# A change to a kernel

A Trainium2 kernel in Tile. Each change is traced through the code before it is run; then its result is given, and at the end why.

## The inputs

From the reference program:

~~~python
D_MODEL = 1024
BATCH = 1
SEQ = 256
DEPTH = 2
HEAD_DIM = 64
MOBA_HEADS = D_MODEL // (2 * HEAD_DIM)
NSA_HEADS = D_MODEL // (2 * HEAD_DIM)
NSA_KV_GROUPS = 2
NSA_HPG = NSA_HEADS // NSA_KV_GROUPS
MOBA_BLOCK = 256
MOBA_TOPK = 3
CMP_LEN = 32
CMP_STRIDE = 16
SLC_BLOCK = 64
SLC_TOPN = 16
WINDOW = 512
Q_CHUNK = 128
RMS_EPS = 1e-6
NEG = -1e9
FORCE_BONUS = 1e4
MOBA_W = MOBA_HEADS * HEAD_DIM
NSA_W = NSA_HEADS * HEAD_DIM
KV_W = NSA_KV_GROUPS * HEAD_DIM
SPLITS = [MOBA_W] * 4 + [NSA_W] + [KV_W] * 6 + [3 * NSA_HEADS] + [NSA_W]
D_IN = sum(SPLITS)
kernel_name = "hybrid_moba_nsa_sandwich_adaln"
_drawn_inputs = setup_inputs
def setup_inputs(seed: int = 0) -> dict:
    key = jax.random.key(seed)
    ks = jax.random.split(key, 16)
    L, D, dh = DEPTH, D_MODEL, HEAD_DIM
    nrm = lambda k, shape, s: jax.random.normal(k, shape, jnp.float32) * s
    return {
        "x": nrm(ks[0], (BATCH, SEQ, D), 1.0),
        "c": nrm(ks[1], (BATCH, D), 1.0),
        "w_ada": nrm(ks[2], (L, D, 3 * D), D ** -0.5),
        "b_ada": nrm(ks[3], (L, 3 * D), 0.01),
        "g_pre": 1.0 + nrm(ks[4], (L, D), 0.1),
        "g_post": 1.0 + nrm(ks[5], (L, D), 0.1),
        "w_in": nrm(ks[6], (L, D, D_IN), D ** -0.5),
        "w_out": nrm(ks[7], (L, D, D), D ** -0.5),
        "pe_k": nrm(ks[8], (L, CMP_LEN, dh), 0.1),
        "pe_v": nrm(ks[9], (L, CMP_LEN, dh), 0.1),
        "w_ck1": nrm(ks[10], (L, CMP_LEN * dh, dh), (CMP_LEN * dh) ** -0.5),
        "w_ck2": nrm(ks[11], (L, dh, dh), dh ** -0.5),
        "w_cv1": nrm(ks[12], (L, CMP_LEN * dh, dh), (CMP_LEN * dh) ** -0.5),
        "w_cv2": nrm(ks[13], (L, dh, dh), dh ** -0.5),
    }
def setup_inputs(seed=0):
    import zlib
    import numpy as np
    out = dict(_drawn_inputs(seed))
    spreads = {}
    factors = {'b_ada': 3.149, 'pe_k': 8.0}
    for name, (base, spread) in spreads.items():
        noise = np.random.default_rng([zlib.crc32(name.encode()), seed]).standard_normal(out[name].shape)
        drawn = base * np.exp(spread * noise) if base else spread * noise
        out[name] = __import__('jax').numpy.asarray(drawn.astype(out[name].dtype))
    for name, factor in factors.items():
        out[name] = (out[name] * factor).astype(out[name].dtype)
    return out
~~~

## The kernel

This version passes the check below. Parts that the changes do not touch are left out, as marked.

~~~python
import numpy as np
import concourse.bacc as bacc
import concourse.bass as bass
import concourse.tile as tile
from concourse import mybir
from concourse.bass_utils import run_bass_kernel_spmd
from concourse.masks import make_identity
F32 = mybir.dt.float32
F32R = mybir.dt.float32r
BF16 = mybir.dt.bfloat16
AF = mybir.ActivationFunctionType
OP = mybir.AluOpType
AX = mybir.AxisListType
PSUM = bass.MemoryType.PSUM
P = 128
S = 256
D = 1024
NT = S // P
KK = D // P
HD = 64
NH = 8
NG = 2
NBLK = 4
T_PAD = 16
# ... lines 25 to 28 left out
SLOPES = [2.0 ** (-(h + 1)) for h in range(NH)]
O_QM, O_KM, O_VM, O_ZM = 0, 512, 1024, 1536
O_QN = 2048
O_KC, O_VC, O_KS, O_VS, O_KW, O_VW = 2560, 2688, 2816, 2944, 3072, 3200
O_GL = 3328
O_ZN = 3352
D_IN = 3864
UNIT = 1024
STAGES = [(0, 1), (1, 1), (2, 2), (4, 2), (6, 2)]
HIGH_ENGINE = (1, 2, 2, 1, 1)
# ... lines 39 to 51 stand in the diff
    def __init__(self, tc, ins, out):
        self.tc = tc
        self.nc = tc.nc
        self.I = ins
        self.out = out
        self.depth = ins["w_ada"].shape[0]
# ... lines 58 to 64 stand in the diff
        self.n += 1
        return f"{base}_{self.n}"
    def tl(self, pool, shape, tag, dtype=F32, bufs=None):
        kw = {} if bufs is None else {"bufs": bufs}
        return pool.tile(shape, dtype, name=self.nm(tag), tag=tag, **kw)
    def constants(self):
        nc = self.nc
        cp = self.cp
        self.ident = cp.tile([P, P], F32, name="ident")
        make_identity(nc, self.ident)
        self.ones = cp.tile([P, 32], F32, name="ones")
        nc.vector.memset(self.ones, 1.0)
# ... lines 77 to 99 left out
        for qt in range(NT):
# ... lines 101 to 130 left out
        pc = self.tl(self.ps, [P, 512], "tr", bufs=2)
# ... lines 132 to 139 left out
    def load_mod_rows(self, l):
        self.rows = self.tl(self.mp, [40, P], "modrows")
        for n, a, b in (("b_ada", 0, 24), ("g_pre", 24, 32), ("g_post", 32, 40)):
            self.nc.sync.dma_start(self.rows[a:b, :],
                                   self.I[n][l].rearrange("(k p) -> k p", p=P))
    def mod_rows(self, bank=("tr", 2)):
        nc = self.nc
        pt = self.tl(self.ps, [P, 512], bank[0], bufs=bank[1])
        nc.tensor.transpose(pt[:, :40], self.rows, self.ident[:40, :40])
        mc = self.tl(self.mp, [P, 40], "modb", bufs=2)
        nc.vector.tensor_copy(mc, pt[:, :40])
        nc.vector.tensor_scalar_add(mc[:, 8:16], mc[:, 8:16], 1.0)
        self.mb = mc
        self.mod = self.tl(self.mp, [P, 24], "mod", bufs=2)
    def ada_loads(self, l, spec, slots=None):
        wv = self.I["w_ada"][l].rearrange("(k p) c -> p k c", p=P)
        nk = UNIT // (spec[0][2] * P)
        units = []
        for u in range(KK // nk):
            for part, k0, n in spec:
                if slots:
                    raw = slots[len(units)].rearrange("p (k c) -> p k c", k=nk)
                else:
                    raw = self.tl(self.rp, [P, nk, n * P], "raw")
                c0 = part * D + k0 * P
                self.nc.sync.dma_start(raw, wv[:, u * nk:(u + 1) * nk, c0:c0 + n * P])
                units.append(raw)
        return units
    def ada_on_pe(self, pm, spec, i, raw, done=0):
        n = spec[0][2]
        nk = UNIT // (n * P)
        turns = 4 // (n * len(spec))
        first = done // len(spec) * nk
        u, part = divmod(i, len(spec))
        for j in range(nk):
            k = u * nk + j
            for c in range(n):
                r = part * n + c if turns == 1 else part + 2 * (k % 2)
                self.nc.tensor.matmul(pm[32 * r:32 * r + 32, :P], self.csz[:, k, :],
                                      raw[:, j, c * P:(c + 1) * P],
                                      start=first <= k < first + turns,
                                      stop=k >= KK - turns and not done)
    def ada_on_dve(self, spec, units):
        nc = self.nc
        w = spec[0][2] * P
        nk = UNIT // w
        acc = self.tl(self.wp, [P, 512], "acc", bufs=2)
        for i, raw in enumerate(units):
            out = acc[:, (i % len(spec)) * w:(i % len(spec) + 1) * w]
            for j in range(nk):
                k = (i // len(spec)) * nk + j
                if k == 0:
                    nc.vector.tensor_scalar_mul(out, raw[:, j], self.cs[:, k:k + 1])
                else:
                    nc.vector.scalar_tensor_tensor(
                        out=out, in0=raw[:, j], scalar=self.cs[:, k:k + 1], in1=out,
                        op0=OP.mult, op1=OP.add)
        return acc
    def ada_sum(self, pm, acc, start=True):
        for j in range(4):
# ... lines 200 to 213 stand in the diff
        m = self.mod.rearrange("p (a k) -> p a k", k=KK)[box]
        at = lambda c: cols[:, c:c + parts * n].rearrange("p (a k) -> p a k", k=n)
        nc.vector.tensor_add(m, at(0), self.mb[:, :24].rearrange("p (a k) -> p a k", k=KK)[box])
        if n * parts < 4:
            nc.vector.tensor_add(m, m, at(2))
        for part, k0, n in spec:
            if part:
                c = part * 8 + k0
# ... lines 222 to 236 stand in the diff
            self.nc.tensor.matmul(pw[:, :P], self.ident, self.ident, start=True, stop=True)
    def gate_rows(self):
        nc = self.nc
        pt = self.tl(self.ps, [P, 512], "tr", bufs=2)
        nc.tensor.transpose(pt[:KK, :P], self.mod[:, 16:24], self.ident)
        row = self.tl(self.mp, [KK, P], "grow")
        nc.scalar.copy(row, pt[:KK, :P])
        dr = self.dp.tile([KK, P], F32, name=self.nm("gdram"), tag="gdram")
        nc.sync.dma_start(dr, row)
        G = self.tl(self.mp, [P, D], "modG")
        nc.sync.dma_start(G, dr.rearrange("k p -> (k p)").unsqueeze(0).broadcast_to([P, D]))
        return G
# ... lines 249 to 257 left out
    def xhat_square(self, t, pool, tag):
        h = self.tl(pool, [P, D], tag)
        ssq = self.tl(self.sp, [P, 2], "ssq")
        for half in range(2):
            cs = slice(half * 512, (half + 1) * 512)
            self.square(h[:, cs], self.x[t][:, cs], ssq[:, half:half + 1])
        return h, ssq
# ... lines 265 to 269 left out
    def hnorm(self, t):
# ... lines 271 to 274 left out
        ts = slice(t * P, (t + 1) * P)
# ... lines 276 to 293 left out
        raw = self.tl(self.rp, [P, UNIT], "raw")
# ... lines 295 to 301 left out
    def split_hi(self, unit, tags=None, eng=None):
        raw, nk, n = unit
        hi = self.tl(self.mp if tags else self.hp, [P, UNIT], tags[0] if tags else "hi", F32R)
# ... lines 305 to 309 left out
    def split_lo(self, unit, hi, tags=None):
        raw, nk, n = unit
        lo = self.tl(self.mp if tags else self.hp, [P, UNIT], tags[1] if tags else "lo", F32R)
# ... lines 313 to 315 left out
    def split(self, unit, tags=None):
        return self.split_lo(unit, self.split_hi(unit, tags), tags)
    def load_split(self, pieces, nk, n, tags=None):
        return self.split(self.load(pieces, nk, n), tags)
    def weights(self, w, cols, tags=()):
        n = sum(b - a for a, b in cols)
        step = UNIT // n
        wv = w.rearrange("(k p) c -> p k c", p=P)
        parts = []
        for k0 in range(0, KK, step):
            nk = min(step, KK - k0)
            hv, lv = self.load_split([wv[:, k0:k0 + nk, a:b] for a, b in cols], nk, n,
                                     tags[k0 // step] if k0 // step < len(tags) else None)
            parts += [(hv[:, j], lv[:, j]) for j in range(nk)]
        return parts
    def mm3(self, out, aH, aL, bH, bL, first, last):
        nc = self.nc
        nc.tensor.matmul(out, aL, bH, start=first, stop=False)
        nc.tensor.matmul(out, aH, bL, start=False, stop=False)
        nc.tensor.matmul(out, aH, bH, start=False, stop=last)
    def tok_mm(self, t, parts, evac):
        n = parts[0][0].shape[-1]
        pj = self.tl(self.ps, [P, 512], "pj", bufs=3)
        ts = slice(t * P, (t + 1) * P)
        for k in range(KK):
# ... lines 341 to 360 stand in the diff
        for i, n in enumerate(("pe_k", "pe_v")):
            nc.sync.dma_start(pe[16 * i:16 * i + 16, :],
                              self.I[n][l].rearrange("(m r) d -> m (r d)", r=2))
        ppe = self.tl(self.ps, [P, 512], "tr", bufs=2)
        nc.tensor.transpose(ppe[:, :32], pe, self.ident[:32, :32])
        R = self.cmpR = self.tl(self.mp, [P, 2, 8, 34], "cmpR")
        for i in range(2):
            src = pj[:, i * S:(i + 1) * S].rearrange("p (a m r) -> p a m r", m=8, r=2)
            for g in range(NG):
                for r in range(2):
                    o = R[r * HD:(r + 1) * HD, i, :, g * 16:(g + 1) * 16].rearrange("p m a -> p a m")
                    s = src[g * HD:(g + 1) * HD, :, :, r]
                    if (g + r) % 2:
                        nc.scalar.copy(o, s)
                    else:
# ... lines 376 to 382 stand in the diff
        w1v = []
        for n in ("w_ck1", "w_cv1"):
# ... lines 385 to 391 stand in the diff
        ph = self.tl(self.ps, [P, 512], "sc", bufs=2)
        for m in range(16):
            for i in range(2):
                nc.tensor.matmul(ph[i * HD:(i + 1) * HD, :33], w1v[i][:, m, :],
                                 R[:, i, m % 8, m // 8:m // 8 + 33],
                                 start=(m == 0), stop=(m == 15))
        hid = self.tl(sp, [P, 32], "hid", bufs=1)
        pb = self.tl(sp, [P, 1], "pbias", bufs=1)
        nc.vector.tensor_copy(pb, ph[:, 32:33])
        nc.vector.tensor_scalar_add(hid, ph[:, :32], pb)
        u = self.tl(sp, [P, 32], "gu", bufs=1)
        nc.vector.tensor_mul(u, hid, hid)
        nc.vector.tensor_scalar(u, u, 0.044715, 1.0, op0=OP.mult, op1=OP.add)
        nc.vector.tensor_mul(u, u, hid)
        nc.scalar.activation(u, u, AF.Tanh, scale=0.7978845608028654)
# ... lines 407 to 415 stand in the diff
        nc.vector.tensor_copy(self.kbd[0:HD, :, 0:16],
                              pk[0:HD, :32].rearrange("p (g t) -> p g t", g=NG))
        nc.vector.tensor_copy(self.kbd[HD:P, :, 16:32],
                              pk[HD:P, :32].rearrange("p (g t) -> p g t", g=NG))
# ... lines 420 to 442 stand in the diff
        nc.vector.tensor_reduce(mx, s, axis=AX.X, op=OP.max)
        nc.vector.tensor_tensor(s, s, mx.unsqueeze(2).broadcast_to([P, n, T_PAD]), op=OP.subtract)
        nc.scalar.activation(sv, sv, AF.Exp)
        sm = self.tl(self.sp, [P, n], "csm", bufs=1)
        nc.vector.tensor_reduce(sm, s, axis=AX.X, op=OP.add)
        nc.vector.reciprocal(sm, sm)
        nc.vector.tensor_mul(sm, sm, self.valid.rearrange("p q h -> p (q h)"))
        nc.vector.tensor_mul(sm.rearrange("p (q h) -> p q h", q=NT),
# ... lines 451 to 456 stand in the diff
                                sv[:, qt * P:(qt + 1) * P], self.ident)
        self.pct = self.tl(self.mp, [P, S], "pct")
        nc.scalar.copy(self.pct, pt[:, :S])
    def softmax(self, sc, h, spans, w):
        nc = self.nc
        n = len(spans)
        s = self.tl(self.wp, [P, 512], "S")
        mn = self.tl(self.sp, [P, n], "mn")
        sm = self.tl(self.sp, [P, n], "sm")
        for i, (a, b) in enumerate(spans):
            nc.vector.tensor_tensor_reduce(
                out=s[:, a:b], in0=sc[:, a:b], in1=self.bias[:, h, S - (b - a):S],
                scale=-1.0, scalar=3.0e38, op0=OP.add, op1=OP.min, accum_out=mn[:, i:i + 1])
            nc.scalar.activation(s[:, a:b], s[:, a:b], AF.Exp, bias=mn[:, i:i + 1], scale=-1.0,
                                 accum_out=sm[:, i:i + 1])
        nc.vector.reciprocal(sm, sm)
# ... lines 473 to 541 stand in the diff
                o = av[j * HD:(j + 1) * HD, :]
                vc = slice(h * HD, (h + 1) * HD)
                if kt == 0:
                    nc.tensor.matmul(o[:, :S], self.vm[:, 0, vc], pts[j][:, :S],
                                     start=True, stop=False)
                else:
                    nc.tensor.matmul(o[:, P:S], self.vm[:, 1, vc], pts[j][:, S:],
                                     start=False, stop=True)
        self.gate_out(av, b)
    def gate_out(self, av, blk):
        nc = self.nc
        y = self.tl(self.mp, [P, S], "ytmp", bufs=1)
        nc.vector.scalar_tensor_tensor(out=y, in0=av[:, :S], scalar=0.5,
                                       in1=self.z[blk // 4][:, blk % 4, :],
                                       op0=OP.mult, op1=OP.mult)
        nc.scalar.copy(self.yH[:, blk, :], y)
        nc.vector.tensor_sub(self.yL[:, blk, :], y, self.yH[:, blk, :].bitcast(F32))
    def out_weights(self, l, i):
        w = self.I["w_out"][l].rearrange("(k p) c -> p k c", p=P)
        k0 = (4, 0)[i]
        for c in range(4):
# ... lines 563 to 588 stand in the diff
        y = self.tl(self.tp, [P, D], "wide")
        part = None
        for i, (cs, po) in enumerate(pos):
            ssq = self.tl(self.sp, [P, 1], f"ssq{i}")
            junk = self.tl(self.wp, [P, 512], "S")
            self.square(junk[:, :po.shape[-1]], po, ssq)
            if i == len(pos) - 1:
                r = self.rstd(part, ssq)
            elif i:
# ... lines 598 to 607 left out
    def ev_a(self, t, pj):
# ... lines 609 to 613 left out
    def ev_v(self, a, b):
        return lambda t, pj: self.nc.scalar.copy(self.vm[:, t, a:b], pj)
    def ev_k(self, pj):
        nc = self.nc
        self.kH = self.tl(self.tp, [P, NG, 2, S], "wide", F32R)
        self.kL = self.tl(self.tp, [P, NG, 2, S], "wide", F32R)
# ... lines 620 to 645 left out
    def ev_q(self, dst, i, scale=0.125):
        return lambda pj: self.nc.scalar.activation(
            dst[:, 2 * i:2 * i + 2].rearrange("p b q -> p (b q)"), pj, AF.Copy, scale=scale)
    def ev_z(self, side, i):
        nc = self.nc
        def f(pj):
            o = self.z[side][:, 2 * i:2 * i + 2].rearrange("p b q -> p (b q)")
            nc.scalar.activation(o, pj, AF.Tanh, scale=0.5)
            nc.vector.scalar_tensor_tensor(out=o, in0=o, scalar=1.0, in1=pj,
                                           op0=OP.add, op1=OP.mult)
        return f
    def start_layer(self):
        self.hH = self.tl(self.mp, [P, KK, S], "hH", F32R)
        self.hL = self.tl(self.mp, [P, KK, S], "hL", F32R)
        self.vsw = self.tl(self.mp, [P, NT, 256], "vsw")
        self.gate = self.tl(self.mp, [P, NT, 24], "gate")
    def alloc_q(self):
        self.qn = self.tl(self.mp, [P, NBLK, S], "modG")
        self.qs = [self.tl(self.mp, [P, NBLK, S], f"qs{j}", F32R) for j in range(2)]
    COLS_A = [(O_VS, O_VS + 128), (O_VW, O_GL + 24)]
    VM0 = 232
    COLS_A0 = COLS_A + [(O_VM, O_VM + VM0)]
    COLS_C = [(O_KC, O_KC + 256)]
    COLS_K = [(O_KS, O_KS + 128), (O_KW, O_KW + 128)]
    def first_layer_start(self):
# ... lines 671 to 675 left out
        spec = [[(0, k, n), (1, k, n)] for k, n in STAGES]
        def loads(s):
            k, n = STAGES[s]
            slots = []
            while len(slots) < 2 * n:
                tag, m = tags.pop(0)
                t = self.tl(self.mp, [P, m, UNIT], tag)
                slots += [t[:, i] for i in range(m)]
            ada = self.ada_loads(l, spec[s], slots)
            ks = slice(k, k + n)
            cols = [self.COLS_A0, [(O_KC, O_KS + 128), (O_KW, O_KW + 128)],
                    [(O_QN, O_QN + 512)], [(O_ZN, O_ZN + 256)]]
            return ada, [self.load([wv[:, ks, a:b] for a, b in c], n, sum(b - a for a, b in c))
                         for c in cols]
        self.load_mod_rows(0)
        ua, uw = loads(0)
        self.warm(WARM[0])
# ... lines 693 to 699 stand in the diff
        pm = self.tl(self.ps, [P, 512], "av", bufs=1)
        def xt(t, q):
            pt = self.tl(self.ps, [P, 512], "tr", bufs=2)
            for j in range(4):
                k = q * 4 + j
                nc.tensor.transpose(pt[:, j * P:(j + 1) * P], xh[t][:, k * P:(k + 1) * P],
                                    self.ident)
            o = xT[q][:, :, t * P:(t + 1) * P]
            pv = pt.rearrange("p (j c) -> p j c", j=4)
            if q:
                nc.scalar.copy(o, pv)
# ... lines 711 to 730 left out
        def project_cols(ks, w, b):
            dst = banks[b // 2]
            w = w[1 + b // 4]
            bs = slice(b % 4 * P, (b % 4 + 1) * P)
# ... lines 735 to 738 left out
        for s, (k0, n) in enumerate(STAGES):
# ... lines 740 to 749 left out
            if s + 1 < len(STAGES):
                ua, uw = loads(s + 1)
                on_dve = ON_VECTOR[s]
                if on_dve:
                    acc = self.ada_on_dve(spec[s + 1], ua[:on_dve])
# ... lines 755 to 759 left out
            for b in range(10):
                if s + 1 < len(STAGES):
                    if b == 0:
                        pm = self.tl(self.ps, [P, 512], "tr", bufs=2)
# ... lines 764 to 766 left out
                    if ADA_AT[s][1] == b:
                        if on_dve:
                            self.ada_sum(pm, acc, False)
                        ev = self.ada_rows(pm)
                    if ADA_AT[s][2] == b:
                        self.ada_cols(spec[s + 1], ev)
                project_cols(ks, w, b)
        return pA, pC, pK, pQ, banks[4]
    def first_layer_rest(self, pA, pC, pK, pQ, pZ):
        nc = self.nc
        self.tables()
        for t in range(NT):
            self.ev_a(t, pA[t][:, :280])
            nc.scalar.copy(self.vm[:, t, :self.VM0], pA[t][:, 280:])
        self.ev_k(pK)
        self.compress_in(0, pC)
        self.alloc_q()
# ... lines 784 to 885 stand in the diff
            self.constants()
            self.load_x_c()
# ... lines 888 to 896 stand in the diff
    for name in NAMES:
        a = np.ascontiguousarray(inputs[name])
        key = f"in_{name}_dram"
        arrays[key] = a
        aps[name] = nc.dram_tensor(key, a.shape, mybir.dt.from_np(a.dtype),
                                   kind="ExternalInput").ap()
    out = nc.dram_tensor("out_0_dram", tuple(inputs["x"].shape), F32,
                         kind="ExternalOutput").ap()
# ... lines 905 to 908 left out
~~~

## The check

Each version is built for the chip and then run in the instruction-level simulator with its race detector on. The run must end, and the outputs must be finite and agree with the reference within bounds. A version can fail by a data race, a semaphore race, a deadlock, NaN or inf, wrong values, a read of memory that it has not written, or a refusal by the build. The simulator fills memory that was never written with NaN and refuses most reads of bytes that still belong to an earlier tile. Tile gives a tile its slot at its first write; tiles of one tag take their slots in the order in which the code first writes them, while other ready work may be reordered; a deadlock over slots is found when the kernel is built. The race detector takes semaphore waits and drains, with what follows from them, as order. Queue order serves between TensorE's matmuls and transposes, except in the row-tile case below; on another engine it does not order a compute instruction's write after an earlier compute instruction's read, whatever the distance. It also counts as data races, when nothing orders them, two engines on one PSUM bank and 32-partition quadrant, reads included; two matmuls from different row tiles of one tiling mode into one bank and quadrant; and two Pool instructions in which different Q7 cores both read or both write the same 16 partitions, the cores being counted from each operand's start partition. A wait on an engine's compute instruction covers its earlier compute instructions. Most reads of SBUF or PSUM bytes last written under another tensor's name are refused, padding included.

## Change 1, to the kernel above

~~~diff
--- before.py
+++ after.py
@@ -39,13 +39,21 @@
 ON_VECTOR = (0, 0, 2, 2)
 ADA_AT = [((1, 1), 2, 3), ((0, 0, 2, 2), 2, 3), ((6, 6), 6, 6), ((2, 5), 5, 6)]
 WARM = (1, 13, 6)
-PLAN = """
-0zn1 0cmp0 0cmp1 0vm0 0nsa0 0nsa3 0km0 0km1 0nsa2 0nsa1 0zm0 0wo0 0gate0 0qm0 0gate1 0gate2
-0qm1 0moba1 0next0 0next1:p 0moba0:s 0zm1:d 0next2 0moba2 0moba3:v 0next3 0wo1 0next4 0out0
-0post0 1h0 0out1 0post1 1V00:d 1h1 1V10 0na 1A0 1V01:d 1C:d 1V11 1A1 1K:d 1Q0 1Q1 1cmp0
-1cmp1 1zn1 1nsa2 1zn0 1nsa0:s 1qm0 1nsa1:t 1qm1 1gate0 1km1:d 1km0 1zm0 1nsa3:v 1moba0:tv
-1moba1:tv 1gate1 1zm1 1moba2 1moba3:s 1gate2 1wo0 1wo1 1out0 1post0 1out1 1post1
-""".split()
+PLANS = ["""
+c0 nS00 zn1.0 nS01 c1 g0 zn1.1 nT00 c2 nS10 vm.0 nT01 c3 vm.1 nS11 km0.0 c4 nT10 nS20 km0.1 nV0 g1
+nT11 qm0.0 nS21 nV1 G qm0.1 nT20 nS30 zm0.0 nT21 nS31 zm0.1 nV2 x0 x1 km1.0 nT30 mS0 km1.1 nT31 x2
+qm1.0 nV3 mT0 mS1 qm1.1 mV0 x3 zm1.0 mT1 mS2 zm1.1 mV1 x4 out0.0 out0.1 mT2 mS3 out1.0 mV2 out1.1
+mT3 out1.2 mV3 out0.2 out0.3 post0
+out1.3 out1.4 out1.5 post1
+""", """
+h0 A.0 V0.0 V1.0 h1 A.1 V0.1 V1.1 K.0 K.1 Q0.0 Q0.1 nS00 C.0 nS01 C.1 nT00 Q1.0 nT01 c0 nS10 Q1.1
+c1 nS11 zn0.0 c2 nT10 zn0.1 c3 nT11 nS20 qm0.0 c4 qm0.1 nV0 nS21 km0.0 nV1 nT20 nS30 km0.1 nT21 g0
+zn1.0 nS31 zn1.1 nV2 nT30 mS0 zm0.0 nT31 g1 zm0.1 nV3 mT0 mS1 G qm1.0 mV0 qm1.1 mT1 km1.0 mV1
+km1.1 mS2 zm1.0 mS3 zm1.1 mT2 out0.0 out0.1 mV2 mT3 out1.0 out1.1 mV3 out1.2 out0.2 out0.3 post0
+out1.3 out1.4 out1.5 post1
+"""]
+AHEAD = 4
+ON_DVE = {"1V0", "1V1"}
 NAMES = ["x", "c", "w_ada", "b_ada", "g_pre", "g_post", "w_in", "w_out",
          "pe_k", "pe_v", "w_ck1", "w_ck2", "w_cv1", "w_cv2"]
 class Trunk:
@@ -58,7 +66,8 @@
         self.n = 0
         self.how = ""
         self.used = set()
-        self.parts, self.pv, self.z = {}, {}, [None, None]
+        self.parts, self.z = {}, [None, None]
+        self.w, self.acc, self.prob, self.pts, self.po = {}, {}, {}, {}, {}
     def pool(self, name, bufs=1, **kw):
         return self.stack.enter_context(self.tc.tile_pool(name=name, bufs=bufs, **kw))
     def nm(self, base):
@@ -200,14 +209,15 @@
             self.nc.tensor.matmul(pm[32 * j:32 * j + 32, :P], self.ones,
                                   acc[:, j * P:(j + 1) * P], start=start, stop=True)
     def ada_rows(self, pm):
-        ev = self.tl(self.wp, [P, P], "accr", bufs=2)
+        ev = self.tl(self.wp, [P, P], "accr", bufs=1)
         self.nc.scalar.copy(ev, pm[:, :P])
         return ev
     def ada_cols(self, spec, ev):
-        nc = self.nc
         pc = self.tl(self.ps, [P, 512], "tr", bufs=2)
-        nc.tensor.transpose(pc[:, :P], ev, self.ident)
-        cols = pc[:, :P].rearrange("p (j r) -> p j r", r=32)[:, :, 0]
+        self.nc.tensor.transpose(pc[:, :P], ev, self.ident)
+        self.ada_mod(spec, pc[:, :P].rearrange("p (j r) -> p j r", r=32)[:, :, 0])
+    def ada_mod(self, spec, cols):
+        nc = self.nc
         part, k0, n = spec[0]
         parts = len(spec)
         box = (slice(None), slice(part, part + parts), slice(k0, k0 + n))
@@ -222,15 +232,15 @@
                 gc = 24 + 8 * (part - 1) + k0
                 nc.vector.tensor_mul(self.mod[:, c:c + n], self.mod[:, c:c + n],
                                      self.mb[:, gc:gc + n])
-    def ada(self, l, spec, on_pe):
-        units = self.ada_loads(l, spec)
-        pm = self.tl(self.ps, [P, 512], "tr", bufs=2)
-        if on_pe:
-            for i, raw in enumerate(units):
-                self.ada_on_pe(pm, spec, i, raw)
-        else:
-            self.ada_sum(pm, self.ada_on_dve(spec, units))
-        self.ada_cols(spec, self.ada_rows(pm))
+    def ada_start(self, l, spec):
+        self.acc[spec[0]] = self.ada_on_dve(spec, self.ada_loads(l, spec))
+    def ada_end(self, spec):
+        acc = self.acc.pop(spec[0])
+        pc = self.tl(self.ps, [P, 512], "tr", bufs=2)
+        for j in range(4):
+            self.nc.tensor.matmul(pc[:, j:j + 1], acc[:, j * P:(j + 1) * P], self.ones[:, 0:1],
+                                  start=True, stop=True)
+        self.ada_mod(spec, pc[:, :4])
     def warm(self, n):
         pw = self.tl(self.ps, [P, 512], "av", bufs=1)
         for _ in range(n):
@@ -341,20 +351,16 @@
             hv, lv = parts[k]
             self.mm3(pj[:, :n], self.hH[:, k, ts], self.hL[:, k, ts], hv, lv, k == 0, k == KK - 1)
         evac(t, pj[:, :n])
-    def col_chunk(self, l, cols, evac, t=None):
-        if t in (None, 0):
-            self.chunk = (self.weights(self.I["w_in"][l], cols),
-                          self.tl(self.ps, [P, 512], "pj", bufs=3))
-        parts, pj = self.chunk
-        lo, hi = (0, S) if t is None else (t * P, (t + 1) * P)
-        for b in range(2):
-            bs = slice(b * P, (b + 1) * P)
-            for k in range(KK):
-                hv, lv = parts[k]
-                self.mm3(pj[:, b * S + lo:b * S + hi], hv[:, bs], lv[:, bs],
-                         self.hH[:, k, lo:hi], self.hL[:, k, lo:hi], k == 0, k == KK - 1)
-        if hi == S:
-            evac(pj)
+    def col_piece(self, parts, b, evac):
+        if b == 0:
+            self.pj = self.tl(self.ps, [P, 512], "pj", bufs=3)
+        bs = slice(b * P, (b + 1) * P)
+        for k in range(KK):
+            hv, lv = parts[k]
+            self.mm3(self.pj[:, b * S:(b + 1) * S], hv[:, bs], lv[:, bs],
+                     self.hH[:, k], self.hL[:, k], k == 0, k == KK - 1)
+        if b == 1:
+            evac(self.pj)
     def compress_in(self, l, pj):
         nc = self.nc
         pe = self.tl(self.mp, [2 * 16, P], "pe")
@@ -376,7 +382,7 @@
                         nc.vector.tensor_copy(o, s)
             nc.vector.tensor_copy(R[:, i, :, 32:34].rearrange("p m c -> p c m"),
                                   ppe[:, i * 16:i * 16 + 16].rearrange("p (c m) -> p c m", c=2))
-    def compress_out(self, l):
+    def cmp0(self, l):
         nc = self.nc
         sp = self.sp
         R = self.cmpR
@@ -385,7 +391,7 @@
             w1 = self.tl(self.rp, [P, 16, HD], "raw")
             nc.sync.dma_start(w1, self.I[n][l].rearrange("(m p) c -> p m c", p=P))
             w1v.append(w1)
-        w2 = self.tl(self.mp, [P, P], "w2")
+        w2 = self.w2 = self.tl(self.mp, [P, P], "w2")
         nc.sync.dma_start(w2[0:HD, 0:HD], self.I["w_ck2"][l])
         nc.sync.dma_start(w2[0:HD, HD:P], self.I["w_ck2"][l])
         nc.sync.dma_start(w2[HD:P, 0:HD], self.I["w_cv2"][l])
@@ -407,9 +413,13 @@
         nc.vector.tensor_scalar(u, u, 1.0, 0.5, op0=OP.add, op1=OP.mult)
         gel = self.tl(sp, [P, NG, 16], "gelu", bufs=1)
         nc.vector.tensor_mul(gel.rearrange("p g t -> p (g t)"), u, hid)
-        grep = self.tl(sp, [P, NG, 4, 16], "gelr", bufs=1)
+        self.gel = gel
+        grep = self.grep = self.tl(sp, [P, NG, 4, 16], "gelr", bufs=1)
         for g in range(NG):
             nc.vector.tensor_copy(grep[HD:P, g], gel[HD:P, g:g + 1, :].broadcast_to([HD, 4, 16]))
+    def cmp1(self):
+        nc = self.nc
+        w2, gel, grep = self.w2, self.gel, self.grep
         pk = self.tl(self.ps, [P, 512], "tr", bufs=2)
         nc.tensor.matmul(pk[:, :32], w2[0:HD, :], gel[0:HD].rearrange("p g t -> p (g t)"),
                          start=True, stop=True)
@@ -420,23 +430,26 @@
         pv = self.tl(self.ps, [P, 512], "tr", bufs=2)
         nc.tensor.matmul(pv[:, :HD], grep[HD:P].rearrange("p g j t -> p (g j t)"),
                          w2[HD:P, 0:HD], start=True, stop=True)
-        self.vx = self.tl(self.mp, [P, NH, HD], "vx")
+        self.vx = self.tl(self.mp, [P, NH, HD], "cmpR")
         nc.vector.tensor_tensor(
             self.vx, pv[:, :HD].unsqueeze(1).broadcast_to([P, NH, HD]),
             self.hmask.unsqueeze(2).broadcast_to([P, NH, HD]), op=OP.mult)
-    def cmp_attn(self):
+    def cmp2(self):
         nc = self.nc
         pt = self.tl(self.ps, [P, 512], "tr", bufs=2)
         for b in range(NBLK):
             nc.tensor.matmul(pt[b * 32:b * 32 + 32, :S], self.kbd[:, b // 2, :],
                              self.qn[:, b, :], start=True, stop=True)
-        st = self.tl(self.wp, [P, 512], "S")
-        nc.scalar.copy(st[:, :S], pt[:, :S])
+        self.cst = self.tl(self.wp, [P, S], "S")
+        nc.scalar.copy(self.cst, pt[:, :S])
+    def cmp3(self):
+        nc = self.nc
+        st = self.cst
         sc = self.tl(self.ps, [P, 512], "sc", bufs=2)
         for qt in range(NT):
             nc.tensor.transpose(sc[:, qt * P:(qt + 1) * P], st[:, qt * P:(qt + 1) * P], self.ident)
         n = NT * NH
-        s = self.tl(self.wp, [P, n, T_PAD], "S")
+        s = self.cpr = self.tl(self.wp, [P, n, T_PAD], "S")
         sv = s.rearrange("p n t -> p (n t)")
         nc.vector.tensor_add(sv, sc[:, :n * T_PAD], self.cbias.rearrange("p q h t -> p (q h t)"))
         mx = self.tl(self.sp, [P, n], "cmx", bufs=1)
@@ -451,6 +464,9 @@
                              sm.rearrange("p (q h) -> p q h", q=NT),
                              self.gate.rearrange("p q (h i) -> p q h i", i=3)[:, :, :, 0])
         nc.vector.tensor_mul(s, s, sm.unsqueeze(2).broadcast_to([P, n, T_PAD]))
+    def cmp4(self):
+        nc = self.nc
+        sv = self.cpr.rearrange("p n t -> p (n t)")
         pt = self.tl(self.ps, [P, 512], "tr", bufs=2)
         for qt in range(NT):
             nc.tensor.transpose(pt[:, qt * P:(qt + 1) * P],
@@ -473,69 +489,75 @@
         if w is not None:
             nc.vector.tensor_mul(sm, sm, w)
         for i, (a, b) in enumerate(spans):
-            if b - a > P and "v" not in self.how or "s" in self.how:
+            if b - a > P:
                 nc.scalar.activation(s[:, a:b], s[:, a:b], AF.Copy, scale=sm[:, i:i + 1])
             else:
                 nc.vector.tensor_scalar_mul(s[:, a:b], s[:, a:b], sm[:, i:i + 1])
         return s
-    def transposed(self, blocks, alt):
+    def transposed(self, blocks):
         nc = self.nc
         pt = self.tl(self.ps, [P, 512], "tr", bufs=2)
         for i, blk in enumerate(blocks):
             nc.tensor.transpose(pt[:, i * P:(i + 1) * P], blk, self.ident)
         ps = self.tl(self.pp, [P, 3 * P], "PT")
-        if alt and "t" in self.how:
-            nc.vector.tensor_copy(ps, pt[:, :3 * P])
-        else:
-            nc.scalar.copy(ps, pt[:, :3 * P])
+        nc.scalar.copy(ps, pt[:, :3 * P])
         return ps
-    def nsa_block(self, b):
+    def nsa_scores(self, b, j):
+        nc = self.nc
+        g, h = b // 2, 2 * b + j
+        self.prob[b, j] = []
+        for qt in range(NT):
+            nk = (qt + 1) * P
+            sc = self.tl(self.ps, [P, 512], "sc", bufs=2)
+            o = sc[:, :2 * nk].rearrange("p (i k) -> p i k", i=2)
+            q = self.qs[j][:, b, qt * P:(qt + 1) * P]
+            nc.tensor.matmul(o, q, self.kL[:, g, :, :nk], start=True, stop=False)
+            nc.tensor.matmul(o, q, self.kH[:, g, :, :nk], start=False, stop=True)
+            self.prob[b, j].append(self.softmax(sc, h, [(0, nk), (nk, 2 * nk)],
+                                                self.gate[:, qt, 3 * h + 1:3 * h + 3]))
+    def nsa_turn(self, b, j):
+        s0, s1 = self.prob.pop((b, j))
+        self.pts[b, j] = [self.transposed([s0[:, i * P:(i + 1) * P], s1[:, i * S:i * S + P],
+                                           s1[:, i * S + P:(i + 1) * S]]) for i in range(2)]
+    def nsa_values(self, b):
         nc = self.nc
         g = b // 2
+        pts = [self.pts.pop((b, j)) for j in range(2)]
         av = self.tl(self.ps, [P, 512], "av", bufs=1)
-        pts = []
+        o = [av[j * HD:(j + 1) * HD, :] for j in range(2)]
         for j in range(2):
-            h = 2 * b + j
-            s01 = []
-            for qt in range(NT):
-                nk = (qt + 1) * P
-                sc = self.tl(self.ps, [P, 512], "sc", bufs=2)
-                o = sc[:, :2 * nk].rearrange("p (i k) -> p i k", i=2)
-                q = self.qs[j][:, b, qt * P:(qt + 1) * P]
-                nc.tensor.matmul(o, q, self.kL[:, g, :, :nk], start=True, stop=False)
-                nc.tensor.matmul(o, q, self.kH[:, g, :, :nk], start=False, stop=True)
-                s01.append(self.softmax(sc, h, [(0, nk), (nk, 2 * nk)],
-                                        self.gate[:, qt, 3 * h + 1:3 * h + 3]))
-            pts.append([self.transposed([s01[0][:, i * P:(i + 1) * P],
-                                         s01[1][:, i * S:i * S + P],
-                                         s01[1][:, i * S + P:(i + 1) * S]], i)
-                        for i in range(2)])
+            nc.tensor.matmul(o[j][:, :S], self.vx[:, 2 * b + j, :], self.pct,
+                             start=True, stop=False)
+        for kt in range(2):
+            for i in range(2):
+                vc = slice(i * P + g * HD, i * P + (g + 1) * HD)
+                for j in range(2):
+                    if kt == 0:
+                        nc.tensor.matmul(o[j][:, :S], self.vsw[:, 0, vc], pts[j][i][:, :S],
+                                         start=False, stop=False)
+                    else:
+                        nc.tensor.matmul(o[j][:, P:S], self.vsw[:, 1, vc], pts[j][i][:, S:],
+                                         start=False, stop=(i == 1))
+        self.gate_out(av, 4 + b)
+    def moba_scores(self, b):
+        nc = self.nc
+        rows = [slice(j * HD, (j + 1) * HD) for j in range(2)]
+        sc = [self.tl(self.ps, [P, 512], "sc", bufs=2) for _ in range(2)]
         for j in range(2):
-            h = 2 * b + j
-            nc.tensor.matmul(av[j * HD:(j + 1) * HD, :S], self.vx[:, h, :], self.pct,
-                             start=True, stop=False)
-        for i in range(2):
-            for j in range(2):
-                o = av[j * HD:(j + 1) * HD, :]
-                vc = slice(i * P + g * HD, i * P + (g + 1) * HD)
-                nc.tensor.matmul(o[:, :S], self.vsw[:, 0, vc], pts[j][i][:, :S],
-                                 start=False, stop=False)
-                nc.tensor.matmul(o[:, P:S], self.vsw[:, 1, vc], pts[j][i][:, S:],
-                                 start=False, stop=(i == 1))
-        self.gate_out(av, 4 + b)
-    def moba_block(self, b):
-        nc = self.nc
+            nc.tensor.matmul(sc[j][:, 0:P], self.qm[rows[j], b, 0:P], self.km[rows[j], b, 0:P],
+                             start=True, stop=True)
+        for j in range(2):
+            nc.tensor.matmul(sc[j][:, P:3 * P], self.qm[rows[j], b, P:S], self.km[rows[j], b, :],
+                             start=True, stop=True)
+        self.prob[b] = [self.softmax(sc[j], 2 * b + j, [(0, P), (P, 3 * P)], None)
+                        for j in range(2)]
+    def moba_turn(self, b):
+        self.pts[b] = [self.transposed([s[:, i * P:(i + 1) * P] for i in range(3)])
+                       for s in self.prob.pop(b)]
+    def moba_values(self, b):
+        nc = self.nc
+        pts = self.pts.pop(b)
         av = self.tl(self.ps, [P, 512], "av", bufs=1)
-        pts = []
-        for j in range(2):
-            rows = slice(j * HD, (j + 1) * HD)
-            sc = self.tl(self.ps, [P, 512], "sc", bufs=2)
-            nc.tensor.matmul(sc[:, 0:P], self.qm[rows, b, 0:P], self.km[rows, b, 0:P],
-                             start=True, stop=True)
-            nc.tensor.matmul(sc[:, P:3 * P], self.qm[rows, b, P:S], self.km[rows, b, :],
-                             start=True, stop=True)
-            s = self.softmax(sc, 2 * b + j, [(0, P), (P, 3 * P)], None)
-            pts.append(self.transposed([s[:, i * P:(i + 1) * P] for i in range(3)], j))
         for kt in range(2):
             for j in range(2):
                 h = 2 * b + j
@@ -563,26 +585,25 @@
             hv, lv = self.load_split([w[:, k0:k0 + 4, c * 256:c * 256 + 256]], 4, 256)
             for j in range(4):
                 self.parts[c, k0 + j] = (hv[:, j], lv[:, j])
-    def out_mm(self, t):
+    OUT = (((0, 512, (4, 5, 6, 7)), (512, D, (4, 5, 6, 7)),
+            (0, 512, (0, 1, 2, 3)), (512, D, (0, 1, 2, 3))),
+           ((0, 512, (4, 5, 6, 7)), (512, 768, (4, 5, 6, 7)), (768, D, (4, 5, 6, 7)),
+            (0, 512, (0, 1, 2, 3)), (512, 768, (0, 1, 2, 3)), (768, D, (0, 1, 2, 3))))
+    def out_piece(self, t, i):
+        a, b, ks = self.OUT[t][i]
         ts = slice(t * P, (t + 1) * P)
-        ks = ((4, 5, 6, 7), (0, 1, 2, 3))
-        if t:
-            cuts = [(0, 512), (512, 768), (768, D)]
-            order = [(i, k4) for i in range(len(cuts)) for k4 in ks]
-        else:
-            cuts = [(0, 512), (512, D)]
-            order = [(i, k4) for k4 in ks for i in range(len(cuts))]
-        pos = [self.tl(self.ps, [P, 512], tag, bufs=n)
-               for tag, n in (("pj", 3), ("pj", 3), ("sc", 2))[:len(cuts)]]
-        for i, k4 in order:
-            a, b = cuts[i]
+        if ks[0] == 4:
+            tag, n = ("sc", 2) if t and i else ("pj", 3)
+            self.po[t, a] = self.tl(self.ps, [P, 512], tag, bufs=n)
+        po = self.po[t, a]
+        for k in ks:
             for c in range(a // 256, b // 256):
-                for k in k4:
-                    hv, lv = self.parts[c, k]
-                    self.mm3(pos[i][:, c * 256 - a:c * 256 - a + 256], self.yH[:, k, ts],
-                             self.yL[:, k, ts], hv, lv, k == 4 and c * 256 == a,
-                             k == 3 and c * 256 + 256 == b)
-        return [(slice(a, b), po[:, :b - a]) for (a, b), po in zip(cuts, pos)]
+                hv, lv = self.parts[c, k]
+                self.mm3(po[:, c * 256 - a:c * 256 - a + 256], self.yH[:, k, ts],
+                         self.yL[:, k, ts], hv, lv, k == 4 and c * 256 == a,
+                         k == 3 and c * 256 + 256 == b)
+    def pos(self, t):
+        return [(slice(a, b), self.po[t, a][:, :b - a]) for a, b, ks in self.OUT[t] if ks[0] == 4]
     def post(self, l, t, pos, G):
         nc = self.nc
         ts = slice(t * P, (t + 1) * P)
@@ -693,7 +714,7 @@
         self.silu_c()
         self.warm(WARM[1])
         xT = [self.tl(self.tp, [P, 4, S], "wide") for _ in range(2)]
-        sq = [self.xhat_square(t, self.mp, ("z", "modG")[t]) for t in range(NT)]
+        sq = [self.xhat_square(t, self.mp, ("z1", "modG")[t]) for t in range(NT)]
         xh = [self.xhat_scale(t, h, self.rstd(ssq[:, 0:1], ssq[:, 1:2]))
               for t, (h, ssq) in enumerate(sq)]
         self.start_layer()
@@ -784,102 +805,136 @@
         for i in range(2):
             self.ev_qn(i)(pQ[i])
         self.first("zn", 0)
-        self.z[1] = self.tl(self.mp, [P, 4, S], "z")
+        self.z[1] = self.tl(self.mp, [P, 4, S], "z1")
         self.ev_z(1, 0)(pZ)
-    def chunk_qm(self, l, i):
-        self.col_chunk(l, [(O_QM + 256 * i, O_QM + 256 * i + 256)], self.ev_q(self.qm, i))
-    def chunk_km(self, l, i):
-        self.col_chunk(l, [(O_KM + 256 * i, O_KM + 256 * i + 256)], self.ev_q(self.km, i, 1.0))
-    def chunk_z(self, l, side, i):
-        o = (O_ZM, O_ZN)[side] + 256 * i
-        self.col_chunk(l, [(o, o + 256)], self.ev_z(side, i))
-    def vm_parts(self, l, a, b):
-        return self.weights(self.I["w_in"][l], [(O_VM + a, O_VM + b)])
     def first(self, name, l):
         fresh = (name, l) not in self.used
         self.used.add((name, l))
         return fresh
-    def step(self, token):
-        l, (name, _, how) = int(token[0]), token[1:].partition(":")
-        kind, i = name.rstrip("0123456789"), name.lstrip("abcdefghijklmnopqrstuvwxyzACKQV")
-        i = int(i or 0)
-        self.how = how
-        if kind == "zn":
-            if self.first("zn", l):
-                self.z[1] = self.tl(self.mp, [P, 4, S], "z")
-            self.chunk_z(l, 1, i)
-        elif kind == "zm":
-            if self.first("zm", l):
-                self.z[0] = self.tl(self.mp, [P, 4, S], "z")
-            self.chunk_z(l, 0, i)
-        elif kind == "vm":
-            p = self.vm_parts(l, self.VM0, 512)
-            for t in range(NT):
-                self.tok_mm(t, p, self.ev_v(self.VM0, 512))
-        elif kind in ("qm", "km"):
+    def load_chunk(self, l, c):
+        self.how = "d" if f"{l}{c}" in ON_DVE else ""
+        w = self.I["w_in"][l]
+        i = int(c[-1]) if c[-1].isdigit() else 0
+        o = {"qm": O_QM, "km": O_KM, "zm": O_ZM, "zn": O_ZN, "Q0": O_QN, "Q1": O_QN,
+             "V0": O_VM, "V1": O_VM}.get(c[:2])
+        if c == "vm":
+            self.w[c] = self.weights(w, [(O_VM + self.VM0, O_VM + 512)])
+        elif c == "A":
+            self.w[c] = self.weights(w, self.COLS_A, (("qm", "km"), ("qs0", "qs1")))
+        elif c in ("C", "K"):
+            self.w[c] = self.weights(w, self.COLS_C if c == "C" else self.COLS_K)
+        elif c[:3] == "out":
+            self.out_weights(l, i)
+        else:
+            self.w[c] = self.weights(w, [(o + 256 * i, o + 256 * i + 256)])
+        self.how = ""
+    def piece(self, l, c, i):
+        if c[:3] == "out":
+            return self.out_piece(int(c[3]), i)
+        n = int(c[-1]) if c[-1].isdigit() else 0
+        w = self.w[c]
+        if c == "vm":
+            self.tok_mm(i, w, self.ev_v(self.VM0, 512))
+        elif c == "A":
+            self.tok_mm(i, w, self.ev_a)
+        elif c[0] == "V":
+            if self.first("vm", l):
+                self.vm = self.tl(self.mp, [P, NT, 512], "vm")
+            self.tok_mm(i, w, self.ev_v(256 * n, 256 * n + 256))
+        elif c[:2] in ("zn", "zm"):
+            side = c[1] == "n"
+            if self.first(c[:2], l):
+                self.z[side] = self.tl(self.mp, [P, 4, S], f"z{side:d}")
+            self.col_piece(w, i, self.ev_z(side, n))
+        elif c[:2] in ("qm", "km"):
             if self.first("qm", l):
                 self.qm = self.tl(self.mp, [P, NBLK, S], "qm")
                 self.km = self.tl(self.mp, [P, NBLK, S], "km")
-            (self.chunk_qm if kind == "qm" else self.chunk_km)(l, i)
-        elif kind == "cmp":
-            (self.cmp_attn if i else lambda: self.compress_out(l))()
-        elif kind in ("nsa", "moba"):
+            ev = self.ev_q(self.qm, n) if c[0] == "q" else self.ev_q(self.km, n, 1.0)
+            self.col_piece(w, i, ev)
+        elif c == "C":
+            self.col_piece(w, i, lambda pj: self.compress_in(l, pj))
+        elif c == "K":
+            self.col_piece(w, i, self.ev_k)
+        else:
+            if self.first("qs", l):
+                self.alloc_q()
+            self.col_piece(w, i, self.ev_qn(n))
+    def step(self, l, token):
+        kind, i = token.rstrip("0123456789"), token.lstrip("abcdefghijklmnopqrstuvwxyzGSTV")
+        n = [int(d) for d in i]
+        if kind == "c":
+            (lambda: self.cmp0(l), self.cmp1, self.cmp2, self.cmp3, self.cmp4)[n[0]]()
+        elif kind in ("nS", "nT", "nV", "mS", "mT", "mV"):
             if self.first("y", l):
                 self.yH = self.tl(self.mp, [P, KK, S], "yH", F32R)
                 self.yL = self.tl(self.mp, [P, KK, S], "yL", F32R)
-            (self.nsa_block if kind == "nsa" else self.moba_block)(i)
-        elif kind == "gate":
-            if i < 2:
-                self.ada(l, [(2, 4 * i, 4)], "p" in how)
+            {"nS": self.nsa_scores, "nT": self.nsa_turn, "nV": self.nsa_values,
+             "mS": self.moba_scores, "mT": self.moba_turn, "mV": self.moba_values}[kind](*n)
+        elif kind == "g":
+            self.ada_end(self.spec(token))
+        elif kind == "x" and n[0] == 0:
+            self.mod_rows()
+        elif kind == "x":
+            self.ada_end(self.spec(token))
+        elif kind == "G":
+            self.G = self.gate_rows()
+        elif kind == "post":
+            self.post(l, n[0], self.pos(n[0]), self.G)
+        elif kind == "h":
+            if n[0] == 0:
+                self.start_layer()
+            self.hnorm(n[0])
+    def spec(self, token):
+        i = int(token[1:])
+        return [(2, 4 * i, 4)] if token[0] == "g" else [((i - 1) // 2, 4 * ((i - 1) % 2), 4)]
+    def plan(self):
+        steps = [(l, t) for l, p in enumerate(PLANS) for t in p.split()]
+        pieces = [i for i, (_, t) in enumerate(steps) if "." in t]
+        loads = {}
+        seen = set()
+        for at, i in enumerate(pieces):
+            l, t = steps[i]
+            c = t.split(".")[0]
+            if c == "out1":
+                c = "out0"
+            if c == "out0":
+                c = "out0" if int(t.split(".")[1]) < (2, 3)[int(t[3])] else "out1"
+            if (l, c) not in seen:
+                seen.add((l, c))
+                loads.setdefault(pieces[max(0, at - AHEAD)], []).append((l, c))
+        adas = [i for i, (_, t) in enumerate(steps) if t[0] in "gx" and t != "x0"]
+        for at, i in enumerate(adas):
+            before = adas[at - 1] + 1 if at else 0
+            loads.setdefault(before, []).append(steps[i])
+        rows = [i for i, (_, t) in enumerate(steps) if t == "x0"][0]
+        loads.setdefault(rows - 20, []).append((0, "rows"))
+        return steps, loads
+    def after_start(self):
+        steps, loads = self.plan()
+        for i, (l, t) in enumerate(steps):
+            for ll, c in loads.get(i, ()):
+                if c == "rows":
+                    self.load_mod_rows(1)
+                elif c[0] in "gx":
+                    self.ada_start(ll + (c[0] == "x"), self.spec(c))
+                else:
+                    self.load_chunk(ll, c)
+            if "." in t:
+                c, p = t.split(".")
+                self.piece(l, c, int(p))
             else:
-                self.G = self.gate_rows()
-        elif kind == "next":
-            if i == 0:
-                self.load_mod_rows(l + 1)
-                self.mod_rows()
-            else:
-                self.ada(l + 1, [((i - 1) // 2, 4 * ((i - 1) % 2), 4)], "p" in how)
-        elif kind == "wo":
-            self.out_weights(l, i)
-        elif kind == "na":
-            self.next_a = self.weights(self.I["w_in"][l + 1], self.COLS_A,
-                                       (("qm", "km"), ("qs0", "qs1")))
-        elif kind == "out":
-            self.pos = self.out_mm(i)
-        elif kind == "post":
-            self.post(l, i, self.pos, self.G)
-        elif kind == "h":
-            if i == 0:
-                self.start_layer()
-            self.hnorm(i)
-        elif kind == "A":
-            self.tok_mm(i, self.next_a, self.ev_a)
-        elif kind == "V":
-            i, t = divmod(i, 10)
-            if self.first("vm", l):
-                self.vm = self.tl(self.mp, [P, NT, 512], "vm")
-            if t == 0:
-                self.pv[i] = self.vm_parts(l, 256 * i, 256 * i + 256)
-            self.tok_mm(t, self.pv[i], self.ev_v(256 * i, 256 * i + 256))
-        elif kind == "C":
-            self.col_chunk(l, self.COLS_C, lambda pj: self.compress_in(l, pj),
-                           i if name[1:] else None)
-        elif kind == "K":
-            self.col_chunk(l, self.COLS_K, self.ev_k)
-        elif kind == "Q":
-            if self.first("qs", l):
-                self.alloc_q()
-            self.col_chunk(l, [(O_QN + 256 * i, O_QN + 256 * i + 256)], self.ev_qn(i))
+                self.step(l, t)
     def run(self):
         from contextlib import ExitStack
         with ExitStack() as self.stack:
             self.cp = self.pool("const")
-            self.rp = self.pool("raw", bufs=8)
+            self.rp = self.pool("raw", bufs=5)
             self.hp = self.pool("split", bufs=8)
             self.mp = self.pool("main", bufs=1)
             self.tp = self.pool("wide", bufs=2)
-            self.wp = self.pool("work", bufs=3)
-            self.pp = self.pool("probT", bufs=3)
+            self.wp = self.pool("work", bufs=6)
+            self.pp = self.pool("probT", bufs=5)
             self.sp = self.pool("small", bufs=4)
             self.dp = self.pool("dram", bufs=2, space=bass.MemoryType.DRAM)
             self.ps = self.pool("psum", bufs=1, space=PSUM)
@@ -888,9 +943,9 @@
             self.vm = self.tl(self.mp, [P, NT, 512], "vm")
             with self.tc.manual_schedule():
                 started = self.first_layer_start()
-            self.first_layer_rest(*started)
-            for token in PLAN:
-                self.step(token)
+            with self.tc.manual_schedule(engines={mybir.EngineType.PE}):
+                self.first_layer_rest(*started)
+                self.after_start()
 def kernel(**inputs):
     nc = bacc.Bacc("TRN2", target_bir_lowering=False, num_devices=1)
     arrays, aps = {}, {}
~~~

### Trace

1. Hunks in order.
- `PLAN` becomes `PLANS`, two step lists, with `AHEAD = 4` and `ON_DVE`.
- The constructor adds dictionaries `w, acc, prob, pts, po`.
- `accr` goes to one buffer. `ada` splits into `ada_start` (raw, acc) and `ada_end` (tr, four one-column matmuls).
- `col_chunk` becomes `col_piece` (pj, two pieces).
- Compression splits into `cmp0`..`cmp4` (raw, w2, gelu, gelr, tr, S, sc, pct). `vx` moves to tag `cmpR`.
- `softmax` and `transposed` lose the `how` choices.
- Attention splits into scores (sc, S), turn (tr, PT) and values (av).
- `out_mm` becomes `out_piece` (pj, sc).
- `z` becomes `z0`/`z1`.
- `step`, `piece`, `load_chunk`, `plan` and `after_start` replace the old dispatcher.
- Pools: raw 8 to 5, work 3 to 6, probT 3 to 5. PE falls under `manual_schedule(engines={PE})`.

2. `ada_end`: does `start=True` four times in one bank lose data? Each matmul writes one column `pc[:, j:j+1]` and finishes its sum over 128 partitions in one instruction. The PSUM page of the Trainium skill says that `first_mm` clears bits, not data, so earlier columns stay. Operands are SBUF fp32 with K=128, M=128, N=1. `ada_mod` reads four columns: for a four-block spec `at(0)` takes 4 of them. Closed by `self.ada_mod(spec, pc[:, :4])`.

3. `vx` on tag `cmpR`, one slot: its first write must follow the last read of `R`. `cmp0` reads `R` in the 32 matmuls; `cmp1` writes `vx` later. Layer 1 writes `cmpR` at `C.1`, after every layer 0 `nV`. Closed.

4. Split pool, 8 slots each for `hi` and `lo`: can live tiles exceed 8? At `zn1.0` the loads are zn1 (2), vm (280 columns, step 3, so 3) and km0 (2): 7. At `vm.0` qm0 enters after zn1 is finished: 7. At piece 12, `qm1.0`: qm1 2, zm1 2, out0 4: 8. At piece 17, `out0.1`: out0 4 and out1 4: 8. At piece 22 A takes two `hi` (its first two pairs are tagged `qm/km` and `qs0/qs1`), and out0's last read was `out1.2`, piece 20. V0 loads at piece 23, and V1 at 24 after `out1.3` finished columns 0 and 1. K loads at `V1.0`, Q0 at `V0.1` after `A.1`. It fits everywhere.

5. Raw pool, 5 slots. `ada_start` loads four units, freed by Vector work. `cmp0` loads two. By step 4 each split waits only on pieces already earlier in the code, so raw tiles drain. No fault here.

6. Tag `S`, 6 slots, counted live. Layer 0: nS00 2, nS01 4, nT00 back to 2, c2 3, nS10 5, nT01 3, c3 3 once `cst` is read, nS11 5, c4 4, nT10 2. Layer 1: nS00 2, nS01 4, nT00 2, nT01 0, nS10 2, nS11 4, c2 5, nT10 3, c3 3, nT11 1, nS20 3. The peak is 5.

7. Tag `PT`, 5 slots. Each `transposed` makes one tile by `ps = self.tl(self.pp, [P, 3 * P], "PT")`, and `nsa_turn` calls it twice. They are last read in `nsa_values(b)`, which pops both `(b, 0)` and `(b, 1)`.
Layer 0: nT00 2, nT01 4, nT10 6, and `nV0` stands after it. Does the sixth block? Its `nc.scalar.copy(ps, pt[:, :3 * P])` waits for `nV0`, holding one of the two `tr` slots. Between it and `nV0` on PE stand `nS20` (sc) and `km0.1` (pj); neither takes `tr` or `PT`. `c4` and so `pct` came earlier. The ACT copy can be passed by other ready ACT work, since only PE is held. So `nV0` runs, frees four slots, and the sixth copy follows. Layer 0 gets through here: nT11 4, nV1 0, nT20 2, nT21 4, nV2 0, and the MoBA blocks stay small.

8. The same count in layer 1, whose plan reads `nT00 Q1.0 nT01 c0 nS10 Q1.1 c1 nS11 zn0.0 c2 nT10 zn0.1 c3 nT11 nS20 qm0.0 c4 qm0.1 nV0`. All layer 0 PT tiles are gone by then.
- nT00 fills PT 1 and 2, nT01 PT 3 and 4.
- nT10 first call: PT 5, the last slot.
- nT10 second call: transposes go into a `tr` bank; its copy to PT 6 waits for PT 1 to be free. That `tr` bank stays held, one of `bufs=2`.
- Of the PSUM tags c3 uses `sc` only, so it passes.
- nT11 first call: transposes take the other `tr` bank; its copy to PT 7 also waits, behind PT 6. Both `tr` banks are held.
- nT11 second call: `pt = self.tl(self.ps, [P, 512], "tr", bufs=2)` has no slot for its first transpose.

9. Who could free anything? PT 1..4 are read only by `nV0`: `pts = [self.pts.pop((b, j)) for j in range(2)]`. On PE in code order, `nV0` is behind the blocked transpose. Is the answer different if PE order were looser? `nV0` starts with `nc.tensor.matmul(o[j][:, :S], self.vx[:, 2 * b + j, :], self.pct, ...)`, and `pct` comes from `c4`, whose `pt` is also tag `tr`, after the blocked tile. Tiles of a tag are first written in code order, so `c4` cannot overtake. The cycle is: PT 6 waits for nV0, nV0 for pct, pct for a `tr` slot behind nT11's second, and that one for the copies into PT 6 and 7. No schedule breaks it.

10. Remaining places. Producers precede readers: `zn0.1` before `nV0`, `zn1.1` before `nV2`, `km1.1` and `qm1.1` before `mS2`, and Q1.1 before `nS20`. `modG` is shared by `qn` and `G`: `c2` reads `qn` before `G` in both layers, and layer 1's `alloc_q` follows `post1`. Space: raw −12 KiB, S +6, PT +3, z +4, vx −2, accr −0.5 per partition, so it shrinks. The `moba_scores` row groups alternate but write different `sc` banks.

11. Weighing: steps 8 and 9 give a slot cycle that needs no particular timing and uses only printed lines. Slot deadlocks are found at build, before any value or race could be seen. The forecast is a deadlock in layer 1 around `nT11`.

Verdict before the run: it deadlocks (chance of passing: 4 in 100).

### Result

The version deadlocked.

~~~text
DeadlockException: Deadlock detected!
Tile PT_634_3392 (needed by I-3393, InstTensorCopy from kernel.py::503) is waiting for a slot of tag 'PT' of pool 'probT' (bufs=5); all of that tag's slots are held by PT_579_3131, PT_581_3137, PT_590_3180, PT_592_3186, PT_632_3386.
Tile tr_641_3441 (needed by I-3442, InstMatmult from kernel.py::501) is waiting for a slot of tag 'tr' of pool 'psum' (bufs=2); all of that tag's slots are held by tr_633_3388, tr_639_3435.
Tile hi_699_3725 (needed by I-3726, InstTensorCopy from kernel.py::316) is waiting for a slot of tag 'hi' of pool 'split' (bufs=8); all of that tag's slots are held by hi_583_3141, hi_586_3147, hi_622_3339, hi_625_3345, hi_652_3477, hi_655_3483, hi_673_3589, hi_676_3595.
Tile raw_766_4034 (needed by I-4035, InstDMACopy from kernel.py::309) is waiting for a slot of tag 'raw' of pool 'raw' (bufs=5); all of that tag's slots are held by raw_698_3723, raw_701_3729, raw_732_3884, raw_735_3890, raw_763_4028.
If the tiles on a line above must be live at the same time, raise bufs= for their tag or give some of them another tag.
  line 960, in kernel: with tile.TileContext(nc) as tc:
~~~

## Trying a fix

Steps 8 and 9 found this cycle: PT_634 is nT10's second copy, holding tr_633; tr_639 is nT11's first bank, tr_641 its second. The hi and raw lines are later loads behind it. Layer 1 must run `c4` and `nV0` before `nT10`.

~~~diff
--- before.py
+++ after.py
@@ -48,5 +48,5 @@
 """, """
 h0 A.0 V0.0 V1.0 h1 A.1 V0.1 V1.1 K.0 K.1 Q0.0 Q0.1 nS00 C.0 nS01 C.1 nT00 Q1.0 nT01 c0 nS10 Q1.1
-c1 nS11 zn0.0 c2 nT10 zn0.1 c3 nT11 nS20 qm0.0 c4 qm0.1 nV0 nS21 km0.0 nV1 nT20 nS30 km0.1 nT21 g0
+c1 nS11 zn0.0 c2 zn0.1 c3 qm0.0 c4 qm0.1 nV0 nT10 nS20 nT11 nS21 km0.0 nV1 nT20 nS30 km0.1 nT21 g0
 zn1.0 nS31 zn1.1 nV2 nT30 mS0 zm0.0 nT31 g1 zm0.1 nV3 mT0 mS1 G qm1.0 mV0 qm1.1 mT1 km1.0 mV1
 km1.1 mS2 zm1.0 mS3 zm1.1 mT2 out0.0 out0.1 mV2 mT3 out1.0 out1.1 mV3 out1.2 out0.2 out0.3 post0
~~~

With `nV0` before `nT10`, PT peaks at 4 of 5 and no `tr` bank waits on a later step. Tag `S` now peaks at 6 of 6 in `c3`: four scores, `cst` and `cpr`. It falls to 4 after `c4`. The order of pieces, and so of loads, is unchanged, and no space is added. What remains is a race or wrong value that the build failure hid. Chance of passing: 80 in 100.

The patched version passed the check.

The patched version passed in the simulator and was not run on a chip. It cures the deadlock and gives up the overlap of `nT10`, `nS20` and `nT11` with the pieces before `nV0`.

"Layer 1 must run" both before `nT10` is too strong: layer 0's `c4 nT10 nS20 km0.1 nV0` gets through. "PT peaks at 4 of 5" holds for layer 1; layer 0 still fills five, and "no `tr` bank waits on a later step" likewise fails there, since the bank of `nT10`'s second copy waits for `nV0`. "6 of 6" for tag `S` is one too many: the first write of `cpr` needs the transposes that read `cst` last, so at most five are live. More PT slots are another place; a sixth alone would still leave both `tr` banks held by the copies of `nT11`, ahead of `c4`.

## Why change 1 failed

The rule comes from the check and the message: a slot is given at first write, and tiles of one tag are first written in code order. So the step that frees a slot for a waiting tile must not need, through its data, the order within a tag or the fixed PE order, anything that can come only after the waiting tile is written. A later tile that can still get its slot, such as the `av` tile of layer 0's `nV0`, does no harm.

Before the change, `1cmp1` made `pct` ahead of layer 1's first `nsa` step. Each block ran its values before the next block's turns, and PE was not yet held to code order there.

On a chip. The build stops while the instructions are being ordered, so no program exists and nothing reaches a chip.

The trace in hindsight. The forecast of a deadlock was right, and steps 8 and 9 decided it. Step 7's count also stands: layer 0 has `c4` before `nT10`, so one copy waits there and `nV0` can free it.

Step 4 is false in "A takes two `hi`". `COLS_A` is 128 + 152 = 280 columns, so the step is 3 and there are three parts; two are tagged and one takes a `hi` slot. The live count stays within 8, so the conclusion holds. The `hi` and `raw` waits in the message do not contradict steps 4 and 5, since PE is already stopped, and the patched version passed with both pools unchanged.

To carry over. When steps are split or reordered, count the live tiles of each tag at every step that makes one. Where a tile must wait for a slot, check that the step freeing the slot, with everything it reads, needs nothing that can come only after the waiting tile, and count the slots of other tags that the wait keeps held.
